# A change to a kernel

A Trainium2 kernel in raw Bass. Each change is traced through the code before it is run; then its result is given, and at the end why.

## The inputs

From the reference program:

~~~python
D_MODEL = 1024
BATCH = 1
SEQ = 256
DEPTH = 2
N_MIXERS = 4
D_FF = 2816
N_MOD = 9
EPS = 1e-6
Q_BLOCK = 128
GRID_W = 64
POOL_WINDOWS = (2, 4, 8, 16)
N_POOL = len(POOL_WINDOWS)
POOL_GROUP = D_MODEL // N_POOL
DIFF_HEADS = 8
DIFF_HEAD_DIM = D_MODEL // DIFF_HEADS // 2
DIFF_V_DIM = 2 * DIFF_HEAD_DIM
ROPE_THETA = 500000.0
ROT_DIM = DIFF_HEAD_DIM // 4
GQA_HEADS = 8
GQA_KV_HEADS = 2
GQA_HEAD_DIM = D_MODEL // GQA_HEADS
GQA_GROUP = GQA_HEADS // GQA_KV_HEADS
GQA_Q_DIM = GQA_HEADS * GQA_HEAD_DIM
GQA_KV_DIM = GQA_KV_HEADS * GQA_HEAD_DIM
AXIAL_THETA = 10000.0
AXIAL_DIM = GQA_HEAD_DIM // 2
CONV_WIDTH = 3
DEPTH_2 = 1
A_HEADS = 8
A_HEAD_DIM = 64
A_WIDTH = A_HEADS * A_HEAD_DIM
MOBA_BLOCK = 256
MOBA_TOPK = 3
MOBA_QCHUNK = 32
ROPE_THETA_2 = 10000.0
B_HEADS = 4
B_HEAD_DIM = 128
B_WIDTH = B_HEADS * B_HEAD_DIM
MLSTM_CHUNK = 64
CONV_WIDTH_2 = 4
D_FF_2 = ((8 * D_MODEL + 3 * 256 - 1) // (3 * 256)) * 256
NORM_EPS = 1e-6
IN_WIDTH = sum(IN_SIZES)
def setup_inputs(seed=0):
    out = dict(first_inputs(seed))
    for name, value in second_inputs(seed + 1).items():
        if name != "x":
            out[name + "_2"] = value
    return out
def setup_inputs(seed=0):
    import zlib
    import numpy as np
    out = dict(_drawn_inputs(seed))
    spreads = {}
    factors = {'norm_mix_g_2': 5.071,
     'b_igate_2': 200.0,
     'mlstm_norm_g_2': 23.625,
     'norm_ffn_g_2': 11.063,
     'norm_final_g_2': 21.585}
    for name, (base, spread) in spreads.items():
        noise = np.random.default_rng([zlib.crc32(name.encode()), seed]).standard_normal(out[name].shape)
        drawn = base * np.exp(spread * noise) if base else spread * noise
        out[name] = __import__('jax').numpy.asarray(drawn.astype(out[name].dtype))
    for name, factor in factors.items():
        out[name] = (out[name] * factor).astype(out[name].dtype)
    return out
~~~

## The kernel

This version passes the check below. Parts that the changes do not touch are left out, as marked.

~~~python
import math
from collections import namedtuple
from contextlib import ExitStack
import numpy as np
import concourse.bass as bass
from concourse import mybir
F32 = mybir.dt.float32
F32R = mybir.dt.float32r
ALU = mybir.AluOpType
ACT = mybir.ActivationFunctionType
AX = mybir.AxisListType
P = 128
D = 1024
S = 256
TB = S // P
KT = D // P
FF = 2816
EPS = 1e-6
PIECE = 2048
BLK = 512
FFW = 256
STEPS = FF // FFW
RAW = 3
RING = 6
NMOD = 9
MCH = 512
A, B, T, M = 4, 5, 6, 7
# ... lines 28 to 39 left out
        self.at = first if i is None else i * per + first
# ... lines 41 to 48 left out
    def next(self, name):
        n = self.n.get(name, 0)
        self.n[name] = n + 1
        if self.i is None:
            return Nth(n)
        return Nth(n, self.i, self.per[name])
    def seen(self, name):
        n = self.n.get(name, 0)
        return n if self.i is None else self.i * self.per[name] + n
# ... lines 58 to 99 left out
def build(nc, d, out):
# ... lines 101 to 103 left out
    def sem(name):
        return ctx.enter_context(nc.semaphore(name))
    with ctx:
        ps = ctx.enter_context(nc.psum_tensor("ps", [P, 8, BLK], F32))
        raw = sb("raw", RAW * PIECE)
        whi = sb("whi", RING * PIECE, F32R)
        wlo = sb("wlo", RING * PIECE, F32R)
# ... lines 111 to 118 left out
        ident = sb("ident", P)
# ... lines 120 to 123 left out
        scol = sb("scol", KT)
# ... lines 125 to 134 left out
        xnt = xn[:, :].rearrange("p (t n) -> p t n", t=TB)
        nth = nthi[:, :].rearrange("p (k s) -> p k s", k=KT)
# ... lines 137 to 166 left out
        ar.at = 4 * MCH * 2 + MCH + TB * FFW
# ... lines 168 to 172 left out
        qkT = ar.take(2 * BLK).rearrange("p (b n) -> p b n", b=2)
        pr = ar.take(2 * BLK).rearrange("p (c t k) -> p c t k", c=2, t=2)
        av = ar.take(BLK).rearrange("p (t k) -> p t k", t=2)
        avT = ar.take(BLK).rearrange("p (t k q) -> p t k q", t=2, k=2)
# ... lines 177 to 201 left out
        ar.at = rest
# ... lines 203 to 213 left out
        hss = small[:, 56:72]
        pcol = small[:, 72:72 + KT]
        csum = small[:, 80:84]
        raw_landed = [sem(f"raw_landed{i}") for i in range(RAW)]
# ... lines 218 to 223 stand in the diff
        silu_done = sem("silu_done")
        h_ready = sem("h_ready")
        ht_hi, ht_lo = sem("ht_hi"), sem("ht_lo")
        mod_landed = [[sem(f"mod_landed{b}{h}") for h in range(2)] for b in range(2)]
        first_landed = [[sem(f"first_landed{i}{h}") for h in range(2)] for i in range(4)]
        first_used = sem("first_used")
        c_landed, g_ready = sem("c_landed"), sem("g_ready")
# ... lines 231 to 235 left out
        rdiag_ready, xs_ready, nt_hi, nt_lo = sem("rdiag_ready"), sem("xs_ready"), sem("nt_hi"), sem("nt_lo")
# ... lines 237 to 281 left out
        START = {"ffn0": 0, "pool": 33, "ffn1": 34, "ffn2": 67, "qkv": 100, "wo": 112, "ffn3": 116, "in": 149,
# ... lines 283 to 310 left out
        def _(sp):
            n = Tally()
            def free_slot(p):
                if p.i is not None or p.first >= RAW:
                    sp.wait_ge(w_hi, p.back(RAW - 2))
                    sp.wait_ge(w_lo, p.back(RAW - 2))
# ... lines 317 to 366 left out
            sp.dma_start(ident[:, :], d["ident"]).then_inc(ident_landed, 16)
# ... lines 368 to 389 left out
            for t in range(TB):
                sp.wait_ge(y_ready, t + 1)
                sp.dma_start(out[0, t * P:(t + 1) * P, :], xnt[:, t, :]).then_inc(out_done, 16)
            sp.wait_ge(out_done, 16 * TB)
        @block.tensor
        def _(pe):
            n = Tally()
            def piece():
                p = n.next("piece")
                pe.wait_ge(w_lo, p.back(-2))
# ... lines 400 to 468 left out
            def turn_inner():
# ... lines 470 to 472 left out
                for k in range(2):
                    for t in range(TB):
                        mm = pe.transpose(o[:, (2 * k + t) * P:(2 * k + t + 1) * P],
                                          sil[:, t, k * P:(k + 1) * P], ident[:, :])
                mm.then_inc(filled[T], 1)
            def turn_one(j, b, into=T):
                pe.wait_ge(drained[b], n.seen(b))
                o = bank(into)
                for k in range(2):
                    mm = pe.transpose(o[:, k * P:(k + 1) * P], sil[:, j, k * P:(k + 1) * P], ident[:, :])
# ... lines 483 to 490 left out
            def turn_chunk():
# ... lines 492 to 494 left out
                for q in range(MCH // P):
                    mm = pe.transpose(o[:, q * P:(q + 1) * P], acc[:, q * P:(q + 1) * P], ident[:, :])
# ... lines 497 to 515 left out
            def gate_row(cols_, h, b):
                o = bank(b)
                for q in range(4):
                    mm = pe.transpose(o[:, q * P:(q + 1) * P], cols_[:, 4 * h + q:4 * h + q + 1].to_broadcast([P, P]), ident[:, :])
                mm.then_inc(filled[b], 1)
            def turn_join(blocks=(0, 1)):
                for t in blocks:
                    j = n.next("join").at
                    if j < TB:
                        pe.wait_ge(rdiag_ready, j + 1)
                    for h in range(2):
                        if j >= TB:
                            pe.wait_ge(xs_ready, 2 * (j - TB) + h + 1)
                        for q in range(4):
                            o, c = ps[:, 2 * t + h, q * P:(q + 1) * P], slice((4 * h + q) * P, (4 * h + q + 1) * P)
                            if j >= TB:
                                mm = pe.transpose(o, xnt[:, t, c], ident[:, :])
                            else:
                                mm = pe.matmul(o, x[:, t, c], rdiag[:, t * P:(t + 1) * P], start=True, stop=True)
                        mm.then_inc(xt_done, 1)
            def turn_half(src, t, h):
                b = ((A, B), (T, M))[t][h]
                o = bank(b)
                for q in range(4):
                    mm = pe.transpose(o[:, q * P:(q + 1) * P], src[:, t, (4 * h + q) * P:(4 * h + q + 1) * P], ident[:, :])
                mm.then_inc(filled[b], 1)
            def ffn_head(f):
                first, s = n.next("turned").at, n.next("sums").at
# ... lines 544 to 551 left out
                for h in range(2):
                    w1.append(views())
                    mm = block_half(o, 0, h, w1[h])
                    if h == 0:
                        turn_one(0, A)
                        turn_join((1,))
# ... lines 558 to 579 left out
            def first_head():
                n.next("turned")
                n.next("sums")
                def half(o, t, h, w):
                    for k in range(4):
                        kk = 4 * h + k
                        mm = three(o, nth[:, kk, t * P:(t + 1) * P], ntl[:, kk, t * P:(t + 1) * P],
# ... lines 587 to 686 left out
            def pool():
# ... lines 688 to 701 left out
                wh, wl = piece()
# ... lines 703 to 705 left out
                for t in range(TB):
                    sums_free(t, s)
                    for g in range(4):
# ... lines 709 to 713 left out
                        for k in (2 * g, 2 * g + 1):
                            mm = three(o, nth[:, k, t * P:(t + 1) * P], ntl[:, k, t * P:(t + 1) * P],
# ... lines 716 to 719 left out
            def turn_four(b, t, src):
                o = bank(b)
                for q in range(4):
                    mm = pe.transpose(o[:, q * P:(q + 1) * P], src(t, q), ident[:, :])
                mm.then_inc(filled[b], 1)
            def half_of_k(o, t, k0, w, start=True):
                for k in range(4):
                    mm = three(o, nth[:, k0 + k, t * P:(t + 1) * P], ntl[:, k0 + k, t * P:(t + 1) * P],
                               w[0][:, k, :], w[1][:, k, :], k == 0, k == 3)
                return mm
            def whole_onto_sums(first):
# ... lines 731 to 736 left out
                    mm = block_half(ps[:, i // 2, :], 0, i % 2, w[i])
                mm.then_inc(sums_done, 1)
                sums_free(1, s)
                for i in range(4):
                    turned(1, i % 2, first)
                    block_half(ps[:, 2 + i // 2, :], 1, i % 2, w[i]).then_inc(w_used, 1)
                    if i == 1:
                        turn_join((0,))
            def diff_attention():
                first = n.next("turned").at
                first_blocks(first)
                w, wo = {}, {}
                def group(b, h, t):
                    if t == 0:
                        w[h] = views()
# ... lines 752 to 758 left out
                def turn_qk(h):
                    pe.wait_ge(roped, 2 if h < 4 else 6)
                    o = bank(T)
                    for i, c0 in enumerate((0, D)):
                        for t in range(TB):
                            mm = pe.transpose(o[:, (2 * i + t) * P:(2 * i + t + 1) * P],
                                              qkv[:, t, c0 + h * P:c0 + (h + 1) * P], ident[:, :])
# ... lines 766 to 775 left out
                def turn_weights(h):
                    pe.wait_ge(mix_ready, 2 * h + 2)
                    o = bank(T)
                    for t in range(TB):
                        for k in range(TB):
                            mm = pe.transpose(o[:, (2 * t + k) * P:(2 * t + k + 1) * P],
                                              av[:, t, k * P:(k + 1) * P], ident[:, :])
                    mm.then_inc(filled[T], 1)
                def mix(h, turned_since=0):
                    pe.wait_ge(drained[T], n.seen(T) - turned_since)
                    for t in range(TB):
                        pe.wait_ge(qkv_read[t], 1 if h < 4 else 4)
                    o = bank(M)
                    for t in range(TB):
                        for k in range(TB):
                            mm = pe.matmul(o[:, t * P:(t + 1) * P], avT[:, t, k, :],
                                           qkv[:, k, 2 * D + h * P:2 * D + (h + 1) * P], start=(k == 0), stop=(k == 1))
                    mm.then_inc(filled[M], 1)
                def out_half(c, k, t):
                    if t == 0 or (c, k) not in wo:
                        wo[c, k] = views()
                    if k == 0 and c == 0:
                        sums_free(t, s)
                        pe.wait_ge(qkv_read[t], 4)
                    pe.wait_ge(nt_lo, 4 * again + 2 * k + t + 1)
                    o = ps[:, 2 * t + c, :]
                    for q in range(4):
                        kk = 4 * k + q
                        mm = three(o, nth[:, kk, t * P:(t + 1) * P], ntl[:, kk, t * P:(t + 1) * P],
                                   wo[c, k][0][:, q, :], wo[c, k][1][:, q, :], kk == 0, kk == KT - 1)
                    if t:
                        mm.then_inc(w_used, 1)
                    return mm
                group(0, 0, 0)
                group(0, 0, 1)
                group(0, 1, 0)
                turn_qk(0)
                group(0, 1, 1)
                scores(0)
# ... lines 815 to 844 left out
                for t in range(TB):
                    for q in range(4):
                        mm = pe.transpose(ps[:, 2 * t + 1, q * P:(q + 1) * P], qkv[:, t, q * P:(q + 1) * P], ident[:, :])
# ... lines 848 to 851 left out
                out_half(0, 0, 0)
# ... lines 853 to 856 left out
                out_half(0, 0, 1)
# ... lines 858 to 861 left out
                out_half(1, 0, 0)
# ... lines 863 to 866 left out
                gate_row(mod_cols(1, 5), 1, T)
                out_half(1, 0, 1)
                pe.wait_ge(heads_normed, 16)
                for t, b in enumerate((A, B)):
                    turn_four(b, t, lambda t, q: qkv[:, t, (4 + q) * P:(5 + q) * P])
                out_half(0, 1, 0)
                out_half(1, 1, 0).then_inc(sums_done, 1)
                out_half(0, 1, 1)
                turn_join((0,))
                out_half(1, 1, 1)
            def second_mix():
                first = n.next("turned").at
                w = {}
                def group(j, h, t):
                    if t == 0:
                        w[h] = views()
                    if h == 0 and j >= 2:
                        pe.wait_ge(blk_read[t], j - 1)
# ... lines 885 to 889 left out
                def gate_products():
                    pe.wait_ge(mix_landed, 16 * 4)
                    o = bank(M)
                    for t in range(TB):
                        for k in range(KT):
                            mm = pe.matmul(o[:, 8 * t:8 * t + 8], xnt[:, t, k * P:(k + 1) * P], w8[:, k, :],
                                           start=(k == 0), stop=(k == KT - 1))
                    mm.then_inc(filled[M], 1)
                def turn_conv(i, b):
                    o = bank(b)
                    for e in range(2):
                        for t in range(TB):
                            q = 2 * (i % 2) + e
                            mm = pe.transpose(o[:, (2 * e + t) * P:(2 * e + t + 1) * P],
                                              convin[:, i // 2, t, q * P:(q + 1) * P], ident[:, :])
                    mm.then_inc(filled[b], 1)
                def turn_gates():
                    pe.wait_ge(gated, 1)
                    o = bank(A)
                    for g in range(2):
                        for t in range(TB):
                            mm = pe.transpose(o[0:4, (2 * g + t) * P:(2 * g + t + 1) * P],
                                              small[:, 8 * t + 4 * g:8 * t + 4 * g + 4], ident[:, :])
                    mm.then_inc(filled[A], 1)
                def turn_rows(src):
                    o = bank(M)
                    for t in range(TB):
                        mm = pe.transpose(o[:, 4 * t:4 * t + 4], src[:, t * P:(t + 1) * P], ident[0:4, 0:4])
# ... lines 918 to 1053 left out
                for t in range(TB):
                    for h in range(2):
                        turn_half(xnt, t, h)
# ... lines 1057 to 1063 left out
            pe.transpose(o[:, 0:NROWS], prow[0:NROWS, :], ident[0:NROWS, 0:NROWS])
            pe.transpose(o[:, 128:200], brow[0][:, :], ident[0:72, 0:72])
            pe.transpose(o[:, 256:328], brow[1][:, :], ident[0:72, 0:72]).then_inc(filled[A], 1)
            pe.wait_ge(consts_set, 3)
            turn_row(gate[0:1, :])
            turn_join((0,))
            sum_chunk()
            turn_join((1,))
            ffn(0, mod_cols(0, 2))
            pool()
            turn_join((0,))
            ffn(1, mod_cols(0, 8))
            ffn(2, mod_cols(1, 2))
            diff_attention()
            ffn(3, mod_cols(1, 8))
            second_mix()
            ffn(4, None)
        @block.scalar
        def _(act):
            n = Tally()
            own = Chain(act, act_chain)
            def make_hi():
                p = n.next("piece")
                act.wait_ge(raw_landed[p.first % RAW], p.lap(RAW) * 32 + 32)
                if p.i is not None or p.first >= RING:
                    act.wait_ge(w_used, p.back(RING - 2))
                s, r = p.first % RING, p.first % RAW
                nc.scalar.activation(whi[:, s * PIECE:(s + 1) * PIECE], raw[:, r * PIECE:(r + 1) * PIECE],
                                     ACT.Copy).then_inc(w_hi, 1)
            def split(k):
                for _ in range(k):
                    make_hi()
# ... lines 1096 to 1108 left out
            def full_with_piece(b, pieces_behind):
                n.next(b)
                act.wait_ge(w_used, n.seen("piece") - (pieces_behind - 1))
# ... lines 1112 to 1117 left out
            def inner_hi(par):
                o = full(T)
                nc.scalar.activation(hthi[:, par * BLK:(par + 1) * BLK], o, ACT.Copy).then_inc(ht_hi, 1)
            def one_hi(par, t):
                o = full(T)
                nc.scalar.activation(hth[:, par, :, t * P:(t + 1) * P], o[:, 0:FFW].rearrange("p (k s) -> p k s", k=2), ACT.Copy)\
# ... lines 1124 to 1128 left out
            def gate_rows(scale, banks=(M, T)):
# ... lines 1130 to 1132 left out
                for h, b in enumerate(banks):
                    gate_row(h, b, scale)
            def gate_row(h, b, scale):
                o = full(b)
                nc.scalar.activation(gate[:, h * BLK:(h + 1) * BLK], o, ACT.Copy, scale=scale).then_inc(drained[b], 1)
# ... lines 1138 to 1142 left out
            def second_half(t, j, g_cols, shift):
                act.wait_ge(xt_done, 4 * j + 2 * t + 2)
                if t == 0:
                    act.wait_ge(g_ready, j + 2)
                for q in range(4):
                    k = 4 + q
                    e = nc.scalar.activation(xnt[:, t, k * P:(k + 1) * P], ps[:, 2 * t + 1, q * P:(q + 1) * P],
                                             ACT.Identity, scale=g_cols[:, k:k + 1],
# ... lines 1151 to 1158 stand in the diff
            def gained_squares(t):
                act.wait_ge(sq_done, n.seen("squares"))
                act.wait_ge(z_ready, t + 1)
                junk = ps[:, 2 * t:2 * t + 2, :].rearrange("p b n -> p (b n)")
                nc.scalar.activation(junk, xnt[:, t, :], ACT.Square, scale=D ** -0.5, accum_out=ssg[:, t:t + 1]).then_inc(zq_done, 1)
            def scaled_rows(t, two_norms=False):
# ... lines 1165 to 1170 left out
                for h in range(2):
                    c = slice(h * BLK, (h + 1) * BLK)
                    nc.scalar.activation(xnt[:, t, c], x[:, t, c], ACT.Copy, scale=r[:, t:t + 1]).then_inc(xs_ready, 1)
            def join(g_cols, shift, splits, tail=None, silu_at=None):
                j = n.next("join").at
# ... lines 1176 to 1180 left out
                if tail is not None:
                    gated_half(1, full_at(B, tail + 1))
                    second_half(0, j, g_cols, shift)
                    one_hi(0, 1)
                    x_hi(0, j)
# ... lines 1186 to 1193 stand in the diff
                squares(1)
                split(splits[3])
                scaled_rows(1)
                return j
            def final_join(g_cols, tail):
                j = n.next("join").at
# ... lines 1200 to 1203 left out
                gated_half(1, full_at(B, tail + 1))
                second_half(0, j, g_cols, None)
                one_hi(0, 1)
                x_hi(0, j)
# ... lines 1208 to 1213 left out
            def ffn_head(f, j, g_cols, shift):
                p = START[f"ffn{f}"]
# ... lines 1216 to 1218 left out
                second_half(1, j, g_cols, shift)
                x_hi(1, j)
# ... lines 1221 to 1230 left out
            def scaled_tiles(k0, j):
                act.wait_ge(g_ready, j)
                g_cols, shift = scol, mod_cols(0, 0)
                for q in range(4):
                    e = nc.scalar.activation(xnt[:, 1, (k0 + q) * P:(k0 + q + 1) * P], ps[:, 2 + k0 // 4, q * P:(q + 1) * P],
                                             ACT.Identity, scale=g_cols[:, k0 + q:k0 + q + 1], bias=shift[:, k0 + q:k0 + q + 1])
                e.then_inc(xn_act, 1)
            def half_hi(t, h):
                act.wait_ge((xn_dve, xn_act)[t], h + 1)
                nc.scalar.activation(nth[:, 4 * h:4 * h + 4, t * P:(t + 1) * P],
                                     xnt[:, t, h * BLK:(h + 1) * BLK].rearrange("p (k s) -> p k s", k=4), ACT.Copy).then_inc(nt_hi, 1)
            def hidden_hi(par, t, b):
                o = full(b)
                nc.scalar.activation(hth[:, par, :, t * P:(t + 1) * P], o[:, 0:FFW].rearrange("p (k s) -> p k s", k=2), ACT.Copy)\
                  .then_inc(ht_hi, 1)
            def first_head():
                split(1)
                act.wait_ge(xt_done, 3)
# ... lines 1249 to 1255 left out
                act.wait_ge(xt_done, 4)
# ... lines 1257 to 1281 left out
            def turned_half_hi(t, h, b):
                o = full(b)
                nc.scalar.activation(nth[:, 4 * h:4 * h + 4, t * P:(t + 1) * P],
                                     o.rearrange("p (k s) -> p k s", k=4), ACT.Copy).then_inc(nt_hi, 1)
# ... lines 1286 to 1292 left out
            def keep_row(dst):
                o = full(M)
                nc.scalar.activation(dst, o[0:1, :], ACT.Copy).then_inc(drained[M], 1)
# ... lines 1296 to 1340 left out
            def scaled_band(t):
                act.wait_ge(rstd_done, TB + t + 1)
                nc.scalar.activation(band[:, 2:4, t, :], band[:, 2:4, t, :], ACT.Copy, scale=rstd[:, t:t + 1]).then_inc(band_s, 1)
# ... lines 1344 to 1363 left out
            def diff_attention(j, g_cols, shift):
                def keep(b, t, o):
                    nc.scalar.activation(qkv[:, t, 0:BLK], o, ACT.Copy).then_inc(drained[A], 1)
                def block(b):
                    act.wait_ge(qkv_full, b + 1)
                    c0 = qkv_cols[b + 2]
                    nc.scalar.activation(qkv[:, 0, c0:c0 + BLK], ps[:, (b + 1) % 2, :], ACT.Copy).then_inc(qkv_read[0], 1)
                def turned_qk(h):
                    o = full(T)
                    nc.scalar.activation(qkT[:, h % 2, 0:S], o[:, 0:S], ACT.Copy, scale=HD1 ** -0.5)
                    nc.scalar.activation(qkT[:, h % 2, S:2 * S], o[:, S:2 * S], ACT.Copy).then_inc(drained[T], 1)
                def exps(h):
                    if h:
                        act.wait_ge(mix_ready, 2 * h)
                    for c, b in enumerate((A, B)):
                        act.wait_ge(top_ready, 2 * h + c + 1)
                        o = full(b)
                        for t in range(TB):
                            i = 2 * c + t
                            e = nc.scalar.activation(pr[:, c, t, :], o[:, t * S:(t + 1) * S], ACT.Exp,
                                                     bias=top[:, i:i + 1], accum_out=total[:, i:i + 1])
                            if t:
                                e.then_inc(drained[b], 1)
                def weights(h):
                    o = full(T)
                    nc.scalar.activation(avT.rearrange("p t k q -> p (t k q)"), o, ACT.Copy).then_inc(drained[T], 1)
# ... lines 1390 to 1428 left out
                for t in range(TB):
                    act.wait_ge(early_turned, t + 1)
                    nc.scalar.activation(nth[:, 0:4, t * P:(t + 1) * P], ps[:, 2 * t + 1, :].rearrange("p (k s) -> p k s", k=4),
                                         ACT.Copy).then_inc(nt_hi, 1)
# ... lines 1433 to 1454 left out
            def second_mix(j, g_cols):
                def keep(b, t, o):
                    nc.scalar.activation(convin[:, b, t, :], o, ACT.Copy).then_inc(drained[A], 1)
# ... lines 1458 to 1471 left out
                def others(b, dst, func=ACT.Copy):
                    act.wait_ge(w_used, START["in"] + 2 * b + 7)
# ... lines 1474 to 1488 left out
                nc.scalar.activation(r0, r0, ACT.Ln, bias=1.0).then_inc(rows_act, 1)
# ... lines 1490 to 1498 left out
                nc.scalar.activation(r1, r1, ACT.Exp, scale=-1.0).then_inc(rows_done, 1)
# ... lines 1500 to 1502 left out
                def decays(h):
                    pass_by(T, A)
                    act.wait_ge(decay_in, h + 1)
                    nc.scalar.activation(decay, decay, ACT.Exp, scale=-1.0).then_inc(decay_out, 1)
# ... lines 1507 to 1518 left out
                def turned_pair():
                    o = full(T)
                    nc.scalar.activation(qTa, o[:, 0:S], ACT.Copy, scale=HDA ** -0.5)
                    nc.scalar.activation(kTa, o[:, S:2 * S], ACT.Copy).then_inc(drained[T], 1)
# ... lines 1523 to 1537 left out
                for h in range(HA + 1):
# ... lines 1539 to 1543 left out
                    if h:
# ... lines 1545 to 1559 left out
                        nc.scalar.activation(paT, o[:, 0:3 * P], ACT.Copy).then_inc(drained[M], 1)
# ... lines 1561 to 1579 left out
            act.sem_inc(w_hi, 1)
# ... lines 1581 to 1614 left out
        def _(dve):
# ... lines 1616 to 1618 left out
            def make_lo():
                p = n.next("piece")
                dve.wait_ge(w_hi, p.back(-2))
                s, r = p.first % RING, p.first % RAW
                hi = whi[:, s * PIECE:(s + 1) * PIECE].bitcast(F32)
                v.tensor_tensor(wlo[:, s * PIECE:(s + 1) * PIECE], raw[:, r * PIECE:(r + 1) * PIECE], hi,
                                ALU.subtract).then_inc(w_lo, 1)
            def split(k):
                for _ in range(k):
                    make_lo()
# ... lines 1629 to 1663 left out
            def keep_turned(at):
                o = full(M)
                c = n.next("sum")
                v.tensor_reduce(csum, o.rearrange("p (q n) -> p q n", q=MCH // P), AX.X, ALU.add).then_inc(csum_done, 1)
# ... lines 1668 to 1675 left out
            def product(j, b):
                s = n.next("silu")
                dve.wait_ge(silu_done, s.at + 1)
                v.tensor_tensor(sil[:, j, :], sil[:, j, :], ps[:, b, FFW:2 * FFW], ALU.mult).then_inc(drained[b], 1)
# ... lines 1680 to 1690 left out
            def one_lo(par, t):
                n.next(T)
                dve.wait_ge(ht_hi, n.next("inner").at + 1)
                v.tensor_tensor(htl[:, par, :, t * P:(t + 1) * P], ps[:, T, 0:FFW].rearrange("p (k s) -> p k s", k=2),
                                hth[:, par, :, t * P:(t + 1) * P].bitcast(F32), ALU.subtract).then_inc(drained[T], 1)
# ... lines 1696 to 1723 left out
            def scaled_tiles(k0, j):
# ... lines 1725 to 1727 left out
                v.engine_nop().then_inc(g_ready, 1)
                dve.wait_ge(xt_done, j)
# ... lines 1730 to 1732 left out
                e.then_inc(xn_dve, 1)
            def hidden_lo(par, t, b):
                pass_by(b)
                dve.wait_ge(ht_hi, n.next("inner").at + 1)
                v.tensor_tensor(htl[:, par, :, t * P:(t + 1) * P], ps[:, b, 0:FFW].rearrange("p (k s) -> p k s", k=2),
                                hth[:, par, :, t * P:(t + 1) * P].bitcast(F32), ALU.subtract).then_inc(drained[b], 1)
# ... lines 1739 to 1856 left out
            def joined(t, last, gated=(M, B)):
# ... lines 1858 to 1863 left out
                if gated:
# ... lines 1865 to 1867 left out
                    v.tensor_tensor(xnt[:, t, :], o, gate[:, :], ALU.mult).then_inc(sums_read[t], 1)
                    dve.wait_ge(sums_read[t], s.at + 1)
                    v.engine_nop().then_inc(gate_used, 1)
                    v.tensor_tensor(x[:, t, :], x[:, t, :], xnt[:, t, :], ALU.add).then_inc(x_ready, 1)
                else:
                    v.tensor_tensor(x[:, t, :], x[:, t, :], o, ALU.add).then_inc(sums_read[t], 1)
# ... lines 1874 to 1876 left out
            def gained(t):
# ... lines 1878 to 1880 left out
                v.tensor_tensor(xnt[:, t, :], x[:, t, :], row, ALU.mult).then_inc(z_ready, 1)
            def normalized(t):
                v.scalar_tensor_tensor(x[:, t, :], x[:, t, :], rstd[:, t:t + 1], row, ALU.mult, ALU.mult).then_inc(x_normed, 1)
            def norm_cols(g_cols, scale):
                dve.wait_ge(drained[M], n.seen(M))
                own.link(v.scalar_tensor_tensor(scol[:, :], scale, 1.0, g_cols, ALU.add, ALU.mult))
                own.wait()
            def first_half(t, j, g_cols, shift):
                dve.wait_ge(xt_done, 4 * j + 2 * t + 1)
                for k in range(4):
                    e = v.tensor_scalar(xnt[:, t, k * P:(k + 1) * P], ps[:, 2 * t, k * P:(k + 1) * P],
# ... lines 1892 to 1897 stand in the diff
                    at = nth[:, 4 * h:4 * h + 4, t * P:(t + 1) * P]
                    v.tensor_tensor(ntl[:, 4 * h:4 * h + 4, t * P:(t + 1) * P],
                                    xnt[:, t, h * BLK:(h + 1) * BLK].rearrange("p (k s) -> p k s", k=4),
                                    at.bitcast(F32), ALU.subtract).then_inc(nt_lo, 1)
            def pool_join(g_cols, shift, scale, last):
                j = n.next("join").at
                norm_cols(g_cols, scale)
                v.engine_nop().then_inc(g_ready, 1)
                joined(0, last, (M, M))
# ... lines 1907 to 1915 stand in the diff
                j = n.next("join").at
                if scale is not None:
                    norm_cols(g_cols, scale)
                    g_cols = scol[:, :]
                v.engine_nop().then_inc(g_ready, 1)
                joined(0, last, gated)
                split(splits[0])
                n.next("rstd")
# ... lines 1924 to 1932 stand in the diff
                split(splits[2])
                n.next("rstd")
                return j, (g_cols, shift)
            def final_join(g_cols, last):
                j = n.next("join").at
                own.link(v.tensor_tensor(scol[:, :], g_cols, cols[:, C_FINAL:C_FINAL + KT], ALU.mult))
                own.wait()
                v.engine_nop().then_inc(g_ready, 1)
# ... lines 1941 to 1947 left out
                first_half(0, j, scol[:, :], None)
# ... lines 1949 to 1954 left out
                return j, (scol[:, :], None)
            def blocks_head(j, cols_, p, keep):
                pass_by(A)
                first_half(1, j, *cols_)
# ... lines 1959 to 1965 left out
            def turned_half_lo(t, h, b):
                pass_by(b)
                dve.wait_ge(nt_hi, n.next("turned half").at + 1)
                v.tensor_tensor(ntl[:, 4 * h:4 * h + 4, t * P:(t + 1) * P],
                                ps[:, b, :].rearrange("p (k s) -> p k s", k=4),
                                nth[:, 4 * h:4 * h + 4, t * P:(t + 1) * P].bitcast(F32), ALU.subtract)\
# ... lines 1972 to 1977 left out
            def scaled_band(t):
                dve.wait_ge(rstd_done, n.next("rstd").at + 1)
                v.tensor_scalar(band[:, 0:2, t, :], band[:, 0:2, t, :], rstd[:, t:t + 1], None, ALU.mult).then_inc(band_v, 1)
            def mix(g):
# ... lines 1982 to 1984 left out
                for k in (2 * g, 2 * g + 1):
                    v.scalar_tensor_tensor(mixed[:, k, :], o[:, (k % 2) * S:(k % 2 + 1) * S], scol[:, k:k + 1], mixed[:, k, :],
                                           ALU.mult, ALU.add).then_inc(pool_mixed, 1)
# ... lines 1988 to 1990 left out
            def mixed_lo(g):
                dve.wait_ge(pool_hi, g + 1)
                v.tensor_tensor(ntl[:, 2 * g:2 * g + 2, :], mixed[:, 2 * g:2 * g + 2, :],
                                nth[:, 2 * g:2 * g + 2, :].bitcast(F32), ALU.subtract).then_inc(pool_lo, 1)
# ... lines 1995 to 2018 left out
            def diff_attention(j, cols_):
                def keep(b, t, o):
                    v.tensor_copy(qkv[:, t, 1024:1024 + BLK], o).then_inc(drained[B], 1)
                def others(b):
                    dve.wait_ge(w_used, START["qkv"] + 2 * b + 7)
                    c0 = qkv_cols[b + 2]
                    v.tensor_copy(qkv[:, 1, c0:c0 + BLK], ps[:, 2 + (b + 1) % 2, :]).then_inc(qkv_read[1], 1)
# ... lines 2026 to 2047 left out
                def weigh(h):
# ... lines 2049 to 2059 left out
                    for t in range(TB):
                        v.scalar_tensor_tensor(av[:, t, :], pr[:, 1, t, :], invl[:, t:t + 1], av[:, t, :],
                                               ALU.mult, ALU.add).then_inc(mix_ready, 1)
# ... lines 2063 to 2093 left out
                for t in range(TB):
                    dve.wait_ge(nt_hi, n.next("turned half").at + 1)
                    v.tensor_tensor(ntl[:, 0:4, t * P:(t + 1) * P], ps[:, 2 * t + 1, :].rearrange("p (k s) -> p k s", k=4),
                                    nth[:, 0:4, t * P:(t + 1) * P].bitcast(F32), ALU.subtract).then_inc(nt_lo, 1)
# ... lines 2098 to 2114 left out
            def second_mix(j, cols_):
                def keep(b, t, o):
                    v.tensor_copy(convin[:, b, t, :], o).then_inc(drained[B], 1)
                def others(b, dst):
                    dve.wait_ge(w_used, START["in"] + 2 * b + 7)
# ... lines 2120 to 2133 left out
                v.tensor_tensor(gz, o[:, 0:16].rearrange("p (t g) -> p t g", t=TB),
                                gbias.unsqueeze(1).to_broadcast([P, TB, 8]), ALU.add).then_inc(gated, 1)
# ... lines 2136 to 2304 left out
                for t in range(TB):
# ... lines 2306 to 2308 left out
                    else:
                        dve.wait_ge(w_used, START["in"] + 25)
# ... lines 2311 to 2334 left out
            v.engine_nop().then_inc(w_lo, 1)
# ... lines 2336 to 2380 left out
        def _(pool):
# ... lines 2382 to 2440 left out
            def head_rms(sums, k):
                own.link(g.tensor_scalar(sums, sums, 1.0 / P, EPS, ALU.mult, ALU.add))
                own.wait()
                g.tensor_tensor(sums, sums, power[:, 0:1].to_broadcast([P, k]), ALU.pow).then_inc(heads_rstd, 1)
            def rope(x1, x2, cos, sin, tmp):
                own.wait()
                g.tensor_tensor(tmp[0], x1, cos, ALU.mult)
                g.tensor_tensor(tmp[1], x2, sin, ALU.mult)
                g.tensor_tensor(tmp[2], x2, cos, ALU.mult)
                own.link(g.tensor_tensor(tmp[3], x1, sin, ALU.mult))
                own.wait()
                g.tensor_tensor(x1, tmp[0], tmp[1], ALU.subtract)
                own.link(g.tensor_tensor(x2, tmp[2], tmp[3], ALU.add))
# ... lines 2454 to 2460 left out
            def join(two_norms=False):
# ... lines 2462 to 2480 left out
            pool.wait_ge(w_hi, 7)
# ... lines 2482 to 2487 left out
            pool.dma_start(mixed.rearrange("p k s -> p (k s)"), broadcast(d["bsum"], KT * S)).then_inc(shift_landed, 16)
            load_chunk(*MOD_LAST[0], behind=1)
            pool.wait_ge(drained[M], n.seen(M) + 4)
            g.tensor_tensor(pcol, mod_cols(0, 5), cols[:, C_POOL:C_POOL + KT], ALU.mult).then_inc(pcol_ready, 1)
            banks_of(0)
# ... lines 2493 to 2498 stand in the diff
            pool.wait_ge(pool_hi, 4)
            pool.wait_ge(pool_lo, 4)
            load_chunks(1)
            banks_of(1)
# ... lines 2503 to 2507 left out
            join()
            load_chunks(2)
            banks_of(2)
            join()
# ... lines 2512 to 2547 left out
            join()
# ... lines 2549 to 2595 left out
~~~

## The check

Each version is built for the chip and then run in the instruction-level simulator with its race detector on. The run must end, and the outputs must be finite and agree with the reference within bounds. A version can fail by a data race, a semaphore race, a deadlock, NaN or inf, wrong values, a read of memory that it has not written, or a refusal by the build. The simulator fills memory that was never written with NaN and refuses most reads of bytes that still belong to an earlier tile.

## Change 1, to the kernel above

~~~diff
--- before.py
+++ after.py
@@ -218,6 +218,7 @@
         w_hi, w_lo, w_used = sem("w_hi"), sem("w_lo"), sem("w_used")
         filled = {b: sem(f"filled{b}") for b in (A, B, T, M)}
         xt_done, xn_dve, xn_act = sem("xt_done"), sem("xn_dve"), sem("xn_act")
+        tiles_dve, tiles_act = sem("tiles_dve"), sem("tiles_act")
         drained = {b: sem(f"drained{b}") for b in (A, B, T, M)}
         sums_done = sem("sums_done")
         sums_read = [sem("sums_read0"), sem("sums_read1")]
@@ -1151,8 +1152,25 @@
                                              bias=0.0 if shift is None else shift[:, k:k + 1])
                 e.then_inc(xn_act, 1)
             def x_hi(t, j):
+                n.next("scaled")
                 for h in range(2):
-                    act.wait_ge((xn_dve, xn_act)[h], 2 * j + t + 1)
+                    act.wait_ge((xn_dve, xn_act)[h], 2 + n.seen("scaled"))
+                    nc.scalar.activation(nth[:, 4 * h:4 * h + 4, t * P:(t + 1) * P],
+                                         xnt[:, t, h * BLK:(h + 1) * BLK].rearrange("p (k s) -> p k s", k=4),
+                                         ACT.Copy).then_inc(nt_hi, 1)
+            def tiles_hi(t, j, g_cols, shift):
+                c = n.next("tiled").at
+                for h in range(2):
+                    act.wait_ge(xt_done, 4 * j + 2 * t + h + 1)
+                    if t == 0 and h == 0:
+                        act.wait_ge(g_ready, j + 2)
+                    for q in (2, 3):
+                        k = 4 * h + q
+                        e = nc.scalar.activation(xnt[:, t, k * P:(k + 1) * P], ps[:, 2 * t + h, q * P:(q + 1) * P],
+                                                 ACT.Identity, scale=g_cols[:, k:k + 1], bias=shift[:, k:k + 1] if shift is not None else 0.0)
+                    e.then_inc(tiles_act, 1)
+                    for scaled in (tiles_dve, tiles_act):
+                        act.wait_ge(scaled, 2 * c + h + 1)
                     nc.scalar.activation(nth[:, 4 * h:4 * h + 4, t * P:(t + 1) * P],
                                          xnt[:, t, h * BLK:(h + 1) * BLK].rearrange("p (k s) -> p k s", k=4),
                                          ACT.Copy).then_inc(nt_hi, 1)
@@ -1186,8 +1204,7 @@
                     split(splits[1])
                 else:
                     split(splits[1])
-                    second_half(0, j, g_cols, shift)
-                    x_hi(0, j)
+                    tiles_hi(0, j, g_cols, shift)
                 split(splits[2])
                 if silu_at is not None:
                     nc.scalar.activation(warm[:, silu_at:silu_at + 1], ident[:, 0:1], ACT.Silu)
@@ -1892,6 +1909,15 @@
                                         g_cols[:, k:k + 1], None if shift is None else shift[:, k:k + 1],
                                         ALU.mult, *(() if shift is None else (ALU.add,)))
                 e.then_inc(xn_dve, 1)
+            def tiles(t, j, g_cols, shift):
+                for h in range(2):
+                    dve.wait_ge(xt_done, 4 * j + 2 * t + h + 1)
+                    for q in (0, 1):
+                        k = 4 * h + q
+                        e = v.tensor_scalar(xnt[:, t, k * P:(k + 1) * P], ps[:, 2 * t + h, q * P:(q + 1) * P],
+                                            g_cols[:, k:k + 1], None if shift is None else shift[:, k:k + 1],
+                                            ALU.mult, *(() if shift is None else (ALU.add,)))
+                    e.then_inc(tiles_dve, 1)
             def x_lo(t, halves=(0, 1)):
                 for h in halves:
                     dve.wait_ge(nt_hi, n.next("turned half").at + 1)
@@ -1907,9 +1933,10 @@
                 joined(1, last, (M, M))
                 dve.wait_ge(rstd_done, n.next("rstd").at + 1)
                 n.next("rstd")
-                split(1)
-                first_half(0, j, scol[:, :], shift)
+                tiles(0, j, scol[:, :], shift)
                 x_lo(0)
+                n.next("piece")
+                dve.wait_ge(w_lo, START["ffn1"] + 2)
                 split(3)
                 return j, (scol[:, :], shift)
             def join(g_cols, shift, splits, last, gated=(M, B), scale=None, tail=False):
@@ -1924,9 +1951,10 @@
                 if tail:
                     n.next(B)
                     product(1, B)
-                first_half(0, j, g_cols, shift)
-                if tail:
+                    first_half(0, j, g_cols, shift)
                     one_lo(0, 1)
+                else:
+                    tiles(0, j, g_cols, shift)
                 x_lo(0)
                 split(splits[1])
                 joined(1, last, gated)
@@ -2493,6 +2521,12 @@
             load_chunk(*MOD_POOL, behind=1)
             rms(turn=False)
             load_chunk(*MOD_HEAD[1], behind=1)
+            piece = START["ffn1"]
+            pool.wait_ge(w_hi, piece + 2)
+            pool.wait_ge(w_lo, piece + 1)
+            s, r = piece % RING, piece % RAW
+            g.tensor_tensor(wlo[:, s * PIECE:(s + 1) * PIECE], raw[:, r * PIECE:(r + 1) * PIECE],
+                            whi[:, s * PIECE:(s + 1) * PIECE].bitcast(F32), ALU.subtract).then_inc(w_lo, 1)
             skip(a=1, b=1, t=1, m=3)
             join()
             pool.wait_ge(pool_diff, 1)
~~~

### Trace

1. The diff, hunk by hunk.
   - New semaphores `tiles_dve` and `tiles_act`.
   - ACT `x_hi`: the threshold `2 * j + t + 1` becomes `2 + n.seen("scaled")`.
   - ACT `tiles_hi`: reads tiles 2 and 3 of bank `2 * t + h`, writes those columns of `xnt`, then writes `nth`.
   - ACT `join`, branch without a tail: `tiles_hi` replaces `second_half` and `x_hi`.
   - DVE `tiles`: reads tiles 0 and 1 of bank `2 * t + h`, writes `xnt`, increments `tiles_dve`.
   - DVE `pool_join`: `split(1)` goes, `tiles` replaces `first_half`, one piece is skipped and a wait on `w_lo` is added.
   - DVE `join`: `first_half` stays with a tail, `tiles` is used otherwise.
   - Pool: computes `wlo` of piece `START["ffn1"]` = 34 and increments `w_lo`.

2. Does the new `x_hi` threshold match the increments? The first norm's `half_hi` waits for `h + 1` on `xn_dve` and `xn_act`, so each stands at 2 afterwards. Each remaining `second_half` is followed by one `x_hi`. The first `x_hi` has seen 1 and waits for 3, and the next waits for 4. On DVE, `first_half` remains in the tail join, in `final_join` and for t = 1 in the heads, which are the same places. The number advances by one per pair, so a middle trip and the last trip match too. The threshold closes on the printed lines.

3. Do the tile counts match? In the first trip c = 0. ACT waits for 1 at h = 0 and for 2 at h = 1 on both semaphores. DVE increments `tiles_dve` once per h, and ACT increments `tiles_act` once per h. In the second trip, c = 1, the thresholds are 3 and 4. Every wait is met by the increment it names. This relies on ACT `tail is not None` and DVE `tail` selecting the same joins; those calls are left out.

4. Could `xnt` be overwritten while PE still reads it? `turn_join` increments `xt_done` after the four tiles of half h. `tiles` waits for `4 * j + 2 * t + h + 1` and writes only columns of that half. For j = 2, t = 0, h = 0 the threshold is 9, met when columns 0 to 511 have been read. ACT has the same threshold for the other two tiles of the half. No PE read is overtaken.

5. Is `xnt` complete when it is read? The Copy into `nth` follows waits on `tiles_dve` and `tiles_act`, so ACT's own write has completed as well. `x_lo` waits on `nt_hi`, which follows both. A same-engine read after write needs such a semaphore according to the Trainium skill's VectorE page, and it is present.

6. What does w_lo = 35 mean on Pool? If piece 33 left the count at 34, the Pool wait for `piece + 1` = 35 would never end. The printed `act.sem_inc(w_hi, 1)` and `v.engine_nop().then_inc(w_lo, 1)` come after the helper definitions, before the left-out lines that must hold each engine's main sequence. They read as an initial 1. `others(b)` agrees: in qkv with b = 3 it waits for w_used = 113, although pieces 0 to 111 make 112, and `out_half` needs `qkv_read` before using any later piece. The convention is count = pieces + 1.

7. Piece 34 under that convention: pieces 0 to 33 give w_lo = 35, and hi of piece 34 gives w_hi = 36. Pool waits for exactly these, and its increment gives 36. DVE skips its index 34, waits for 36, then makes 35, 36 and 37. Increments from two engines reach one semaphore, but each side waits for the other's value, so no wait can be met by the wrong increment.

8. Piece 34's slots: `wlo` slot 34 % 6 = 4 belonged to piece 28. `make_hi` waited w_used ≥ 34 − 4 = 30, and 28's use brings the count to 1 + 29 = 30. `raw` slot 34 % 3 = 1 is reloaded by piece 37 only after both semaphores reach 36. The operands lie in SBUF, with the same dtypes as DVE's instruction. The memory side closes.

9. Could the Pool wait block its own `join()`? It needs ACT's hi of piece 34 before Pool's next join. If ACT made that piece only after waiting for this join's `rstd`, the two would wait on each other. ACT's join lines 1176-1180 and the `splits` of that call are left out, so this cannot be settled. It remains a possible fault, not a shown one.

10. Which PSUM banks do DVE and ACT read during tiles? Formerly, for t = 0, `first_half` read `ps[:, 2 * t, ...]`, bank 0, and `second_half` read `ps[:, 2 * t + 1, ...]`, bank 1. Now for t = 0, h = 0, DVE reads `ps[:, 0, 0:256]` and ACT reads `ps[:, 0, 256:512]`. Both ranges are in bank 0 on all 128 partitions, hence in all four quadrants. For h = 1 both are in bank 1.

11. Does anything order those reads? DVE waits on `xt_done >= 4 * j + 1`; ACT waits on the same number and on `g_ready >= j + 2`. That `g_ready` comes from an `engine_nop` before DVE's `joined`, so it does not place ACT after the tiles. ACT waits on `tiles_dve` only after issuing its own two reads, and DVE never waits on `tiles_act`. At j = 2 both engines can be released by xt_done = 9, and at h = 1 both by 10. Neither direction has an edge.

12. Does disjointness save it? The columns are disjoint, and both accesses are reads, so no byte is contested. The Trainium skill's PSUM page says that ScalarE and VectorE on the same bank × quadrant at once raise a collision, reads against reads included and disjoint columns included, with wrong data for the readers. The other printed paths separate the engines by bank (`keep` uses A and B, `block` and `others` use different banks) or by a semaphore (`one_lo` waits on `ht_hi`). Here neither holds.

13. Weighing: counts, slots and `xnt` ordering close. The Pool wait is an open deadlock risk in left-out lines. The unordered ACT and DVE reads of one bank are visible in print, occur in each join without a tail, and are released by the same semaphore value, so overlap is the expected schedule. The forecast is a PSUM bank conflict, first met in the earliest join that uses `tiles`; the main doubt is whether the check reports two disjoint reads.

Verdict before the run: it fails with a data race (chance of passing: 32 in 100).

### Result

The version failed with a data race.

~~~text
PsumBankConflict: PSUM bank conflict (core 0): Activation READ(ps) and the earlier DVE READ(ps) both use PSUM bank 0, partitions 0-31, and nothing orders them: the earlier instruction is DVE instruction #266 and engine Activation is only synchronized with DVE instructions through #261.
Prior Instruction I-8562 : DVE TensorScalarPtr out=[dt.float32@xn_set+128:[[2048, 128], [1, 128]]] in=[dt.float32@ps_set+128:[[4096, 128], [1, 128]], dt.float32@scol_set+1:[[8, 128], [1, 1]], dt.float32@modc_set+49:[[144, 128], [1, 1]]] op0=AluOpType.mult reverse0=False op1=AluOpType.add reverse1=False apply_transpose=False is_tensor_scalar_addr=False is_scalar_tensor_tensor=False is_tensor_tensor_scan=False negate_second_output=False  update:S[tiles_dve]++1
Current Instruction I-6696 : ACT Activation wait:S[g_ready]>=3 out=[dt.float32@xn_set+256:[[2048, 128], [1, 128]]] in=[dt.float32@ps_set+256:[[4096, 128], [1, 128]], dt.float32@modc_set+50:[[144, 128], [1, 1]], dt.float32@scol_set+2:[[8, 128], [1, 1]], 0] func=ActivationFunctionType.Identity 
~~~

## Trying a fix

Steps 10 to 12 found this. The Activation read at ps+256 waits for g_ready>=3, so j = 1 and c = 0; it knows DVE only through #261, while #266 reads ps+128 in bank 0. A repair must put the wait on `tiles_dve` before ACT's reads, for both halves.

~~~diff
--- before.py
+++ after.py
@@ -1165,4 +1165,5 @@
                     if t == 0 and h == 0:
                         act.wait_ge(g_ready, j + 2)
+                    act.wait_ge(tiles_dve, 2 * c + h + 1)
                     for q in (2, 3):
                         k = 4 * h + q
@@ -1170,6 +1171,5 @@
                                                  ACT.Identity, scale=g_cols[:, k:k + 1], bias=shift[:, k:k + 1] if shift is not None else 0.0)
                     e.then_inc(tiles_act, 1)
-                    for scaled in (tiles_dve, tiles_act):
-                        act.wait_ge(scaled, 2 * c + h + 1)
+                    act.wait_ge(tiles_act, 2 * c + h + 1)
                     nc.scalar.activation(nth[:, 4 * h:4 * h + 4, t * P:(t + 1) * P],
                                          xnt[:, t, h * BLK:(h + 1) * BLK].rearrange("p (k s) -> p k s", k=4),
~~~

The increment counted follows DVE's two reads of the half, so ACT enters bank 0 after them, and bank 1 likewise, while DVE may already be one bank ahead. DVE waits for nothing from ACT between its two increments, so the edge closes no cycle. No count changes. The remaining risk is a second fault behind the first: Pool's piece 34, or a later reuse of bank 0 in left-out lines; both look ordered through `w_lo` and `nt_hi`. Chance of passing: 82 in 100.

The patched version passed the check.

The pass confirms that the missing edge was the fault, and that neither the Pool wait for piece 34 nor the new counts fail in the simulator; the patched version was not run on a chip. The patch cures the fault. It gives up ACT and DVE reading their tiles of one half together; DVE may still read the second bank while ACT reads the first. The wait need not stand on ACT's side, as the text before the run says: a wait on `tiles_act` added before DVE's reads of each half would have ordered the same pair.

## Why change 1 failed

The deciding rule is in the Trainium skill's PSUM page: two engines are kept apart by bank × quadrant, and two reads at disjoint columns count. Before the change the banks themselves protected these lines, since `first_half` read bank `2 * t` and `second_half` bank `2 * t + 1`. By that page an overlap on a chip raises `PSUM_COLLISION` and mostly returns wrong data to the readers.

The trace in hindsight. The forecast was right, and steps 10 to 12 decided it. The worked numbers "j = 2" and "xt_done = 9" in steps 4 and 11 belong to a later join, and whether that join uses `tiles` stands in left-out lines; at the reported pair j = 1, so the `xt_done` waits of both engines are released at 4 + 1 = 5. Step 3 relied on left-out calls, step 6 inferred the initial 1, and step 9 left a Pool deadlock open. The patched version leaves the Pool wait and the counts as they were and passes, so in the simulator these doubts are settled. Step 13's doubt, whether two disjoint reads are reported, is settled by the message.

To carry over. When work on PSUM is divided among TensorE, VectorE and ScalarE, list the bank and quadrant each reads or writes at each step, and where two engines share both, look for a semaphore edge; disjoint columns and read-only access do not separate them.
